# A change to a kernel

A Trainium2 kernel in raw Bass. Each change is traced through the code before it is run; then its result is given, and at the end why.

## The inputs

From the reference program:

~~~python
D_MODEL = 1024
BATCH = 1
SEQ = 512
DEPTH = 2
N_MIXERS = 2
MIX_WIDTH = D_MODEL
X_WIDTH = D_MODEL // 4
N_X_HEADS = 4
X_HEAD_DIM = X_WIDTH // N_X_HEADS
SEQ_MIX_WIDTH = MIX_WIDTH - X_WIDTH
LIN_HEAD_DIM = 128
N_LIN_HEADS = SEQ_MIX_WIDTH // LIN_HEAD_DIM
CONV_WIDTH = 4
CHUNK = 64
SB_HEAD_DIM = 64
N_SB_HEADS = SEQ_MIX_WIDTH // SB_HEAD_DIM
SB_BLOCK = 128
N_MEM = 256
D_FF = 4 * D_MODEL
EPS = 1e-6
N_A_LAYERS = (DEPTH + 1) // 2
N_B_LAYERS = DEPTH // 2
IN_A = 4 * SEQ_MIX_WIDTH + 2 * N_LIN_HEADS + X_WIDTH
IN_B = 3 * SEQ_MIX_WIDTH + X_WIDTH
DEPTH_2 = 1
MEM_LEN = 256
POOL_WIDTH = D_MODEL // 2
POOL_WINDOWS = (2, 4, 8, 16)
POOL_GROUPS = len(POOL_WINDOWS)
POOL_GROUP_WIDTH = POOL_WIDTH // POOL_GROUPS
DIFF_HEADS = 4
DIFF_HEAD_DIM = 64
DIFF_V_DIM = 2 * DIFF_HEAD_DIM
Q_WIDTH = DIFF_HEADS * 2 * DIFF_HEAD_DIM
ATTN_WIDTH = DIFF_HEADS * DIFF_V_DIM
MIX_WIDTH_2 = POOL_WIDTH + ATTN_WIDTH
Q_BLOCK = 128
ROPE_THETA = 10000.0
CROSS_HEADS = 4
NORM_EPS = 1e-6
def setup_inputs(seed=0):
    out = dict(first_inputs(seed))
    for name, value in second_inputs(seed + 1).items():
        if name != "x":
            out[name + "_2"] = value
    return out
def setup_inputs(seed=0):
    import zlib
    import numpy as np
    out = dict(_drawn_inputs(seed))
    spreads = {}
    factors = {'mem_norm': 3.485,
     'dt_bias_a': 8.0,
     'g_mix_2': 8.0,
     'pool_scale_2': 8.0,
     'lambda_q1_2': 8.0,
     'lambda_k1_2': 8.0,
     'lambda_q2_2': 4.113,
     'lambda_k2_2': 8.0,
     'g_subln_2': 34.511,
     'g_cross_2': 8.0,
     'g_mem_2': 8.0,
     'g_mlp_2': 16.411,
     'g_final_2': 8.03}
    for name, (base, spread) in spreads.items():
        noise = np.random.default_rng([zlib.crc32(name.encode()), seed]).standard_normal(out[name].shape)
        drawn = base * np.exp(spread * noise) if base else spread * noise
        out[name] = jnp.asarray(drawn.astype(out[name].dtype))
    for name, factor in factors.items():
        out[name] = (out[name] * factor).astype(out[name].dtype)
    return out
~~~

## The kernel

This version passes the check below. Parts that the changes do not touch are left out, as marked.

~~~python
import numpy as np
import concourse.bass as bass
from concourse import mybir
from contextlib import ExitStack
F32 = mybir.dt.float32
F32R = mybir.dt.float32r
ALU = mybir.AluOpType
ACT = mybir.ActivationFunctionType
AX = mybir.AxisListType
P = 128
S = 512
D = 1024
KD = D // P
NB = S // P
MEM = 256
MB = MEM // P
# ... lines 17 to 19 left out
UC = 256
# ... lines 21 to 23 left out
PHASES = [
    ("A.mem", 2, "act"), ("B.mem", 2, "act"),
    ("A.qkv", 9, "dve"), ("A.memq", 1, "dve"), ("A.bg", 1, "dve"), ("A.gate", 3, "dve"),
# ... lines 27 to 29 left out
    ("C.mem", 8, "act"), ("C.cq", 4, "dve"), ("C.co", 4, "dve"), ("C.mlp", 32, "dve"),
]
U0, NU, KIND = {}, {}, []
for _name, _n, _kind in PHASES:
    U0[_name], NU[_name] = len(KIND), _n
# ... lines 35 to 37 left out
SPLITS = ["mem", "A.in", "A.mix", "A.mlp", "B.in", "B.mix", "B.mlp", "C.in", "C.mix", "mem2", "C.cross", "C.att", "C.mlp"]
SUMS = ["mem", "A.in", "A.post", "A.mlp", "A.post2", "B.in", "B.post", "B.mlp", "B.post2", "C.in", "mem2",
        "C.cross", "C.mlp", "final"]
PARAMS = [("mem_norm", KD), ("pre_mix0", KD), ("pre_mix1", KD), ("post_mix0", KD), ("post_mix1", KD),
# ... lines 42 to 60 left out
DF_OFF = [896, 1024, 512, 0]
DF_WID = [128, 256, 384, 512]
LAM_INIT = 0.8 - 0.6
SEMAPHORES = """
at bc bcast_mm bg bg_tr bt cb_zero const_in conv conv0 df_a df_at df_bc df_exp df_g df_mask df_max
df_nm df_o df_r0 df_ri df_rs df_rt df_s df_sq df_ss df_tr df_w dt_exp dt_pre dtm eg_exp
emptied_act emptied_dve eps first0 first1 first2 first3 gate_silu gated gc_mm head_sc hh hi hi0 hl kbt kn kv_t kv_tr l2rt l2sq
l2ss lam lam_act lo load0 load1 lo0 lt lt_mm lv_p lv_x lv_y lv_yc ma_exp ma_max ma_nm ma_o ma_out ma_p
ma_pt ma_ri ma_s ma_tr mem2_in mem_in0 mem_in1 mem_in2 mem_in3 mixed o_done obc obs ors ort osq oss out_dma
# ... lines 70 to 76 stand in the diff
    with ctx:
        def sb(name, shape, dt=F32, scope=ctx, align=32):
            return scope.enter_context(nc.sbuf_tensor(name, shape, dt, align_bytes=align))
        sems = {}
        for name in SEMAPHORES.split():
            sems[name] = ctx.enter_context(nc.semaphore(name))
        PAR = sb("PAR", [P, NPAR])
        RT = sb("RT", [P, NB])
        RSC = sb("RSC", [P, NB])
# ... lines 86 to 88 left out
        MST = sb("MST", [P, 2, 4, NB])
# ... lines 90 to 93 left out
        HL = sb("HL", [P, KD, S], F32R, align=2048)
        HH = sb("HH", [P, KD, S], F32R)
        XT = sb("XT", [P, KD, S])
        STG = [sb(f"STG{i}", [P, KD, UC]) for i in range(2)]
        WH = [sb(f"WH{i}", [P, KD, UC], F32R) for i in range(2)]
        WL = [sb(f"WL{i}", [P, KD, UC], F32R) for i in range(2)]
        Y = sb("Y", [P, KD, S])
# ... lines 101 to 104 left out
        KT_MEM = [sb(f"KT_MEM{i}", [P, 2, MEM]) for i in range(2)]
        V_MEM = [sb(f"V_MEM{i}", [P, MB, UC]) for i in range(2)]
        PS = ctx.enter_context(nc.psum_tensor("PS", [P, 8, 512], F32))
        PSF = PS[:, :, :].rearrange("p b n -> p (b n)")
        def con(name, width=P):
            return CON[:, CCOL[name]:CCOL[name] + width]
        def par(name, i=0, n=1):
            return PAR[:, PCOL[name] + i:PCOL[name] + i + n]
        def tile(t, i):
            if isinstance(i, int):
                return t[:, i, :]
            return t[:, bass.ds(i, 1), :].rearrange("p a n -> p (a n)")
        with ExitStack() as sc:
# ... lines 118 to 124 stand in the diff
            CX = sb("CX", [P, 2, S], scope=sc)
            BGT = sb("BGT", [12, S], scope=sc)
            SMALL = sb("SMALL", [P, 8, 24], scope=sc)
            RQK = sb("RQK", [P, 2 * NT, NB], scope=sc)
            HS = [sb(f"HS{i}", [P, 8, NB], scope=sc) for i in range(2)]
            ORT = [sb(f"ORT{i}", [P, 2, NB], scope=sc) for i in range(2)]
            ST8 = [sb(f"ST8{i}", [P, P], scope=sc) for i in range(2)]
            VN = [sb(f"VN{i}", [P, P], scope=sc) for i in range(2)]
            TMP = [[sb(f"TMP{i}_{j}", [P, S], scope=sc) for j in range(3)] for i in range(2)]
# ... lines 134 to 147 left out
        with ExitStack() as sc:
# ... lines 149 to 154 left out
            LAM = sb("LAM", [P, 8], scope=sc)
            PA = sb("PA", [P, 2, 16 + S], scope=sc)
            DST = sb("DST", [P, 5, 4 * NB], scope=sc)
            DMX = sb("DMX", [P, 2, 2, NB], scope=sc)
        with ExitStack() as sc:
            CQ = sb("CQ", [P, KD, S], scope=sc)
            MX2 = sb("MX2", [P, KD, MEM], scope=sc)
            MH2 = sb("MH2", [P, KD, MEM], F32R, scope=sc)
            ML2 = sb("ML2", [P, KD, MEM], F32R, scope=sc)
            CK = sb("CK", [P, KD, MEM], scope=sc)
            CV = sb("CV", [P, MB, D], scope=sc)
# ... lines 166 to 197 left out
            return out_
        def run_phase(eng, name, fn):
            for u, pairs in segments(name):
                if pairs is None:
                    fn(u, None, 0)
                else:
                    with eng.Fori(0, pairs) as i:
                        fn(u, i, 2)
                        fn(u + 1, i, 2)
        def emptied(kind, u, j, i=None, step=0):
            return lin(EMPTIED[kind][u] + j + 1, 2 * step, i)
        SQ_BASE = {name: 8 * n for n, name in enumerate(SUMS)}
        NORMS = [n for n in SUMS if not n.startswith("mem")]
        def sums_done(n):
            return SUMS.index(n) + 1
        def bcast_done(n):
            return NORMS.index(n) + 1
        def copies_done(n):
            return sum(1 for x in NORMS[:bcast_done(n)] if x not in POSTS)
        def split_done(q, k):
            return 8 * SPLITS.index(q) + k + 1
        def added(m):
# ... lines 220 to 224 left out
        def _(sp):
            for k in range(0, KD, 2):
                sp.dma_start(STG[0][:, k:k + 2, :].rearrange("p k n -> p (k n)"),
                             ws[0, :, k * UC:(k + 2) * UC]).then_inc(sems[f"first{k // 2}"], 16)
# ... lines 229 to 239 left out
        def _(pool):
# ... lines 241 to 258 left out
            def zero_y(L):
                pool.wait_ge(sems["x_new"], 16 * L + 8)
                pool.memset(Y[:, :, :], 0.0).then_inc(sems["y_zero"], 1)
            sum_squares("mem", MEM)
# ... lines 263 to 289 left out
            pool.wait_ge(sems["x_new"], 32)
# ... lines 291 to 293 left out
            sum_squares("mem2", MEM)
# ... lines 295 to 298 left out
        def _(pe):
            I_ = con("ident")
            def mm(o, l, r, start, stop, **kw):
                return pe.matmul(o, l, r, start=start, stop=stop, **kw)
            def sum_tokens(name, nt=NB):
                m = SQ_BASE[name] + KD - 1
                pe.wait_ge(sems["sqa"], 6 * sums_done(name))
# ... lines 306 to 309 left out
                if before and before[-1] in POSTS:
                    pe.wait_ge(sems["y_scaled"], 8 * POSTS.index(before[-1]) + KD)
# ... lines 312 to 318 left out
            def spread_tokens(name):
                pe.wait_ge(sems["rsc"], sums_done(name))
                for b in range(NB):
                    last = mm(PS[:, 4, b * P:(b + 1) * P], RSC[:, b:b + 1].to_broadcast([P, P]), I_, True, True)
                last.then_inc(sems["bc"], 1)
            def wait_bank(u, j, i=None, step=0):
                if u >= 2:
                    kind = KIND[u - 2]
                    pe.wait_ge(sems[f"emptied_{kind}"], emptied(kind, u - 2, j, i, step))
            def product(u, i, step, xh, xl, split=None, between=None, tiles=2, ready="hl", halfway=None):
                s = u % 2
                pe.wait_ge(sems["lo"], lin(u + 1, step, i))
                def step_k(j, k):
                    bank = PS[:, 2 * s + j, :]
                    wh, wl = WH[s][:, k, j * P:(j + 1) * P], WL[s][:, k, j * P:(j + 1) * P]
                    mm(bank, wh, xh[:, k, :], k == 0, False)
                    mm(bank, wh, xl[:, k, :], False, False)
                    return mm(bank, wl, xh[:, k, :], False, k == KD - 1)
# ... lines 337 to 355 left out
            def projection(name, split=None, norm=None, after=None, halfway=None):
                def fn(u, i, step):
                    r = u - U0[name]
                    first = r == 0 and i is None
                    product(u, i, step, HH, HL,
                            split=(lambda k: split_done(split, k)) if first and split else None,
                            between=(lambda: spread_tokens(norm)) if norm and r == 1 and i is None else None,
                            tiles=1 if name == "A.bg" else 2, halfway=halfway if first else None)
                    if norm and first:
                        sum_tokens(norm)
# ... lines 366 to 368 left out
                if after:
                    after(NU[name] - 1)
            def memory_rows(u, xh, xl, split=None):
                s = u % 2
                if u == 0:
                    for k in range(KD):
                        if k < KD - 2:
                            pe.wait_ge(sems["lo0"], k // 2 + 1)
                        else:
                            pe.wait_ge(sems["lo"], 1)
                        pe.wait_ge(sems["hl"], split_done(split, k))
                        for t in range(MB):
                            bank = PS[:, t, 0:UC]
                            xs = slice(t * P, (t + 1) * P)
                            mm(bank, xh[:, k, xs], WH[0][:, k, :], k == 0, False)
                            mm(bank, xl[:, k, xs], WH[0][:, k, :], False, False)
                            last = mm(bank, xh[:, k, xs], WL[0][:, k, :], False, k == KD - 1)
# ... lines 386 to 395 stand in the diff
                            pe.wait_ge(sems["hl"], split_done(split, k))
                        mm(bank, xh[:, k, xs], WH[s][:, k, :], k == 0, False)
                        mm(bank, xl[:, k, xs], WH[s][:, k, :], False, False)
                        last = mm(bank, xh[:, k, xs], WL[s][:, k, :], False, k == KD - 1)
                    last.then_inc(sems["tile"], 1)
            def memory_attention(a, q, k, v, chunks, dh):
                def scores(h):
                    e = h % 2
                    if h >= 2:
                        pe.wait_ge(sems["ma_exp"], 4 * (4 * a + h - 1))
                    for b in range(NB):
                        for c in range(chunks):
                            last = mm(PSF[:, (4 * e) * 512 + b * MEM:(4 * e) * 512 + (b + 1) * MEM], blk(q(h, c), b), k(h, c),
                                      c == 0, c == chunks - 1)
                    last.then_inc(sems["ma_s"], 1)
                def turn(h):
# ... lines 412 to 415 left out
                    for b in range(NB):
                        for m in range(MB):
                            last = pe.transpose(PS[:, 4 * e + 2 + m, b * P:(b + 1) * P],
                                                PROB[e][:, b * MEM + m * P:b * MEM + (m + 1) * P], I_)
                    last.then_inc(sems["ma_tr"], 1)
                def weigh(h):
                    e = h % 2
                    pe.wait_ge(sems["ma_pt"], 4 * a + h + 1)
                    for c in range(chunks):
                        for m in range(MB):
                            o = PS[e * 64:e * 64 + 64, 4 * e + 2, :] if dh == 64 else PS[:, 4 * e + 2 + c, :]
                            last = mm(o, v(h, c, m), blk(PROBT[e], m, 512), m == 0, m == MB - 1)
# ... lines 428 to 437 left out
            def turn_values(name):
                def fn(r):
                    for j in range(2):
# ... lines 441 to 445 left out
                        for b in range(NB):
                            last = pe.transpose(PS[:, 5 + t % 2, b * P:(b + 1) * P], blk(Y[:, t % 2, :], b), I_)
                        last.then_inc(sems["vtr"], 1)
                return fn
            def mlp(L):
                name = "ABC"[L] + ".mlp"
# ... lines 452 to 458 left out
                with pe.Fori(0, QUARTERS - 1) as q:
                    for r in range(n4):
                        product(ub + 4 + r, q, 8, UPH, UPL, ready="ul",
                                split=(lambda k: lin(32 * L + k + 1, 8, q)) if r == 0 else None)
                    for r in range(n4):
                        product(ub + 8 + r, q, 8, HH, HL)
                for r in range(n4):
                    product(ub + 28 + r, None, 0, UPH, UPL, ready="ul",
                            split=(lambda k: 32 * L + 24 + k + 1) if r == 0 else None)
# ... lines 468 to 470 left out
            def delta_net():
                def per(n, k, e, g):
                    return lin(2 * (k - 1) + e + 1, 2 * n, g)
                with pe.Fori(0, H_LIN // 2) as g:
                    for e in range(2):
                        pe.wait_ge(sems["head_sc"], per(1, 1, e, g))
                        for ty, (o, r) in enumerate([(0, con("tri_le")), (1, I_), (2, I_)]):
# ... lines 478 to 481 left out
                    for e in range(2):
# ... lines 483 to 489 left out
                        for b in range(NB):
                            pe.transpose(PS[:, 4 * e + 3, b * P:(b + 1) * P], blk(KNS[e], b), I_)
# ... lines 492 to 494 left out
                        for b in range(NB):
                            last = pe.transpose(PS[:, 4 * e, b * P:(b + 1) * P], blk(VS[e], b), I_)
                        last.then_inc(sems["rows"], 1)
                    for lv in range(7):
                        for e in range(2):
# ... lines 500 to 502 left out
                            for b in range(NB):
                                last = mm(PS[:, 4 * e + 1, b * P:(b + 1) * P], blk(BT[e], b),
                                          blk(XX[e], b) if lv else I_, True, True)
# ... lines 506 to 548 left out
                    for e in range(2):
                        pe.wait_ge(sems["ors"], per(1, 1, e, g))
                        for b in range(NB):
                            last = mm(PS[:, 4 * e, b * P:(b + 1) * P], ORT[e][:, 1, b:b + 1].to_broadcast([P, P]), I_, True, True)
# ... lines 553 to 618 left out
            def layer_c_mixer():
# ... lines 620 to 632 left out
                def turn(h, r):
# ... lines 634 to 636 left out
                    for j in ((0,), (1, 3), (2,))[r]:
                        for b in range(j, NB):
                            o = SB_OFF[j] + (b - j) * P - 512 * r
                            last = pe.transpose(PS[:, 7, o:o + P], DP0[h % 2][:, DF_OFF[b] + j * P:DF_OFF[b] + (j + 1) * P], I_)
# ... lines 641 to 675 left out
                    for b in range(NB):
                        last = mm(PS[:, 7, NB * h + b:NB * h + b + 1], blk(SQ[:, h, :], b), con("ones")[:, 0:1], True, True)
                last.then_inc(sems["df_ss"], 1)
            def head_factors():
                pe.wait_ge(sems["df_rs"], 3)
                for h in range(4):
                    for b in range(NB):
                        last = mm(PS[:, 4 + h, b * P:(b + 1) * P], COEF[:, NB * h + b:NB * h + b + 1].to_broadcast([P, P]),
                                  I_, True, True)
# ... lines 685 to 704 stand in the diff
            pe.wait_ge(sems["kv_t"], 2)
            def beside_gate(n):
                for t in (2 * n, 2 * n + 1):
                    pe.wait_ge(sems["l2sq"], t + 1)
                    for b in range(NB):
                        last = mm(PS[:, 6, NB * t + b:NB * t + b + 1], blk(SQ[:, t % 4, :], b), con("ones")[:, 0:1], True, True)
                    last.then_inc(sems["l2ss"], 1)
                if n == 0:
                    pe.wait_ge(sems["emptied_dve"], emptied("dve", U0["A.bg"], 1))
                    for b in range(NB):
                        last = pe.transpose(PS[:, 5, b * 12:(b + 1) * 12], blk(BGT[:, :], b), I_[0:12, 0:12])
# ... lines 716 to 725 left out
            memory_attention(0, lambda h, c: MQ[(h % 2) * 64:(h % 2) * 64 + 64, h // 2, :],
                             lambda h, c: KT_MEM[0][(h % 2) * 64:(h % 2) * 64 + 64, h // 2, :],
                             lambda h, c, m: V_MEM[0][:, m, h * 64:h * 64 + 64], 1, 64)
# ... lines 729 to 732 left out
            projection("B.qk", split="B.in", norm="B.in")
# ... lines 734 to 738 left out
            memory_attention(1, lambda h, c: MQB[(h % 2) * 64:(h % 2) * 64 + 64, h // 2, :],
                             lambda h, c: KT_MEM[1][(h % 2) * 64:(h % 2) * 64 + 64, h // 2, :],
                             lambda h, c, m: V_MEM[1][:, m, h * 64:h * 64 + 64], 1, 64)
# ... lines 742 to 745 left out
            projection("C.u", split="C.in", norm="C.in")
# ... lines 747 to 751 left out
            for r in range(4):
                memory_rows(U0["C.mem"] + 2 * r, MH2, ML2, "mem2" if r == 0 else None)
                if r == 0:
                    sum_tokens("mem2", MB)
                memory_rows(U0["C.mem"] + 2 * r + 1, MH2, ML2)
                if r in (1, 2):
                    pr = r - 1
                    pe.wait_ge(sems["emptied_act"], emptied("act", U0["C.mem"] + 2 * pr + 1, 1))
                    if pr:
                        pe.wait_ge(sems["kv_t"], 4)
                    for f in range(4):
                        for t in range(MB):
                            last = pe.transpose(PS[:, 5 + f // 2, (f % 2) * MEM + t * P:(f % 2) * MEM + (t + 1) * P],
                                                Y[:, 2 * pr + t, f * P:(f + 1) * P], I_)
                        if f % 2:
                            last.then_inc(sems["kv_tr"], 1)
            projection("C.cq", split="C.cross", norm="C.cross")
            pe.wait_ge(sems["kv_t"], 6)
# ... lines 770 to 776 left out
        def _(act):
            def A(o, i, f, **kw):
                return act.activation(o, i, f, **kw)
            def split_hi(u, i=None, step=0):
                s = u % 2
                act.wait_ge(sems[f"load{s}"], lin(16 * (u // 2 + s), 8 * step, i))
                if u >= 2:
                    act.wait_ge(sems["tile"], lin(2 * u - 2, 2 * step, i))
                A(WH[s][:, :, :], STG[s][:, :, :], ACT.Copy).then_inc(sems["hi"], 1)
# ... lines 786 to 792 left out
            def operand(q, sums, src, gain, ready, used=None, hh=HH, n=S):
                if used is not None:
                    act.wait_ge(sems["tile"], 2 * used)
                for k in range(KD):
                    ready(k)
                    A(hh[:, k, 0:n], src[:, k, 0:n], ACT.Copy, scale=par(gain, k)).then_inc(sems["hh"], 1)
                    square(sums, k, src[:, k, 0:n], n)
            def root(name, nt=NB):
                act.wait_ge(sems["ss"], sums_done(name))
                A(RT[:, 0:nt], PS[:, 4, 0:nt], ACT.Sqrt, scale=1.0 / D, bias=EPST[:, 0:1]).then_inc(sems["sqrt"], 1)
            def factor(name):
                act.wait_ge(sems["bc"], bcast_done(name))
                A(RS[:, :], PS[:, 4, :], ACT.Copy).then_inc(sems["rs"], 1)
            def units(name, norm=None, evac=None, behind=None, post=None):
                def fn(u, i, step):
                    first = u == U0[name] and i is None
                    if norm and first:
                        root(norm)
                        if u + 2 < UNITS:
                            split_hi(u + 2)
                        factor(norm)
# ... lines 814 to 816 left out
                    if post and u == U0[name] + NU[name] - 1:
                        root(post)
                    if not (norm and first) and u + 2 < UNITS:
                        split_hi(u + 2, i, step)
# ... lines 821 to 823 left out
            def memory_unit(u, dst, norm=None):
                if norm:
                    root(norm, MB)
                    split_hi(u + 2)
                    act.wait_ge(sems["rsc"], sums_done(norm))
                for t in range(MB):
                    act.wait_ge(sems["tile"], 2 * u + t + 1)
                    A(dst(t), PS[:, 2 * (u % 2) + t, 0:UC], ACT.Copy, scale=RSC[:, t:t + 1]).then_inc(sems["emptied_act"], 1)
                if not norm:
                    split_hi(u + 2)
            def mlp(L):
                name = "ABC"[L] + ".mlp"
                sums = ("A.post2", "B.post2", "final")[L]
# ... lines 837 to 840 left out
                for r in range(4):
                    if r == 0:
                        root(name)
                        split_hi(ub + 2)
# ... lines 845 to 847 left out
                    if r:
                        split_hi(ub + r + 2)
                with act.Fori(0, QUARTERS - 1) as q:
                    for r in range(4):
                        split_hi(ub + 4 + r + 2, q, 8)
                    for r in range(4):
                        for j in range(2):
                            up(ub + 8 + r, q, 8, 2 * r + j, j, q)
                        split_hi(ub + 8 + r + 2, q, 8)
                for r in range(4):
                    if r < 3 and ub + 28 + r + 2 < UNITS:
                        split_hi(ub + 28 + r + 2)
                    for k in (2 * r, 2 * r + 1):
                        act.wait_ge(sems["emptied_dve"], emptied("dve", ub + 28 + r, k % 2))
                        square(sums, k, (XT if L == 2 else Y)[:, k, :])
                root(sums)
                if L == 2:
                    factor(sums)
                else:
                    split_hi(ub + 33)
            def out_tile(name, sums):
                def evac(u, i, step, j):
                    k = 2 * (u - U0[name]) + j
                    act.wait_ge(sems["tile"], 2 * u + j + 1)
                    bank = PS[:, 2 * (u % 2) + j, :]
                    square(sums, k, bank)
                    A(Y[:, k, :], bank, ACT.Copy).then_inc(sems["emptied_act"], 1)
                return evac
            def x_new(name, k):
                act.wait_ge(sems["x_new"], 8 * POSTS.index(name) + k + 1)
            def memory_attention(a, dh, dst, scale):
                def soft(h):
# ... lines 880 to 883 left out
                    for b in range(NB):
                        A(PROB[e][:, b * MEM:(b + 1) * MEM], PSF[:, 2048 * e + b * MEM:2048 * e + (b + 1) * MEM], ACT.Exp,
                          scale=scale, bias=MST[:, e, 1, b:b + 1], accum_out=MST[:, e, 2, b:b + 1]).then_inc(sems["ma_exp"], 1)
                def turned(h):
# ... lines 888 to 891 left out
                    A(PROBT[e], PSF[:, 2048 * e + 1024:2048 * e + 2048], ACT.Copy).then_inc(sems["ma_pt"], 1)
                def result(h):
                    e = h % 2
                    act.wait_ge(sems["ma_o"], 4 * a + h + 1)
                    if dh == 64:
                        last = A(dst(h, 0), PS[64 * e:64 * e + 64, 4 * e + 2, :], ACT.Copy)
                    else:
                        for c in range(2):
                            last = A(dst(h, c), PS[:, 4 * e + 2 + c, :], ACT.Copy)
# ... lines 901 to 910 left out
            def mix_hi(q, k, src):
                A(HH[:, k, :], src, ACT.Copy).then_inc(sems["hh"], 1)
            def delta_net():
                def per(n, k, e, g):
                    return lin(2 * (k - 1) + e + 1, 2 * n, g)
                with act.Fori(0, H_LIN // 2) as g:
                    for e in range(2):
                        vt = QKV[:, bass.ds(g * 2 + 12 + e, 1), :].rearrange("p a n -> p (a n)")
                        A(VS[e], vt, ACT.Copy).then_inc(sems["v_copy"], 1)
# ... lines 920 to 925 left out
                    for lv in range(1, 7):
                        for e in range(2):
# ... lines 928 to 930 left out
                            A(YT[e], PS[:, 4 * e + 1, :], ACT.Copy).then_inc(sems["lv_yc"], 1)
# ... lines 932 to 934 left out
                    for e in range(2):
                        act.wait_ge(sems["ow"], per(1, 1, e, g))
                        A(ORT[e][:, 0, :], ORT[e][:, 0, :], ACT.Sqrt, scale=1.0 / P)\
                            .then_inc(sems["ort"], 1)
                    for e in range(2):
                        act.wait_ge(sems["obc"], per(1, 1, e, g))
                        A(BT[e], PS[:, 4 * e, :], ACT.Copy).then_inc(sems["obs"], 1)
                    for e in range(2):
                        act.wait_ge(sems["o_done"], per(1, 1, e, g))
            def stick_breaking():
                def logs(n):
# ... lines 946 to 951 left out
                    A(SP[e], SP[e], ACT.Exp, scale=-1.0).then_inc(sems["sb_e"], 1)
# ... lines 953 to 967 left out
            def pair_out(g):
                act.wait_ge(sems["sb_o"], 2 * g + 2)
                A(HH[:, g, :], PS[:, 6 + g % 2, :], ACT.Copy).then_inc(sems["hh"], 1)
            def values(name, dst):
                def fn(r):
                    for j in range(2):
                        t = 2 * r + j
                        act.wait_ge(sems["vtr"], VIDX[name] + t + 1)
                        A(dst[:, t, :, :].rearrange("p b n -> p (b n)"), PS[:, 5 + t % 2, :], ACT.Copy).then_inc(sems["vrow"], 1)
                return fn
            def value_units(name, dst):
                turned = values(name, dst)
                for r in range(NU[name]):
                    if r:
                        turned(r - 1)
                    split_hi(U0[name] + r + 2)
                turned(NU[name] - 1)
# ... lines 985 to 992 stand in the diff
            act.wait_ge(sems["gains_in"], 16)
            for k in range(0, KD, 2):
                act.wait_ge(sems[f"first{k // 2}"], 16)
                A(WH[0][:, k:k + 2, :], STG[0][:, k:k + 2, :], ACT.Copy).then_inc(sems["hi"] if k == KD - 2 else sems["hi0"], 1)
                act.wait_ge(sems[f"mem_in{k // 2}"], 16)
                for kk in (k, k + 1):
                    A(MH[:, kk, :], MX[:, kk, :], ACT.Copy, scale=par("mem_norm", kk)).then_inc(sems["hh"], 1)
            split_hi(1)
# ... lines 1001 to 1023 stand in the diff
                act.wait_ge(sems["emptied_dve"], emptied("dve", u, j, i, step))
                w = par("conv", 4 * t) if i is None else PAR[:, bass.ds(i * (8 * step) + (PCOL["conv"] + 4 * t), 1)]
                if u > U0["A.qkv"]:
                    act.wait_ge(sems["silu"], lin(t - 1, 2 * step, i))
                A(CONV_ACC[j], CONV_IN[j][:, 0:S], ACT.Copy, scale=w).then_inc(sems["conv0"], 1)
                if j:
                    for jj in range(2):
                        tt = 2 * (u - U0["A.qkv"]) + jj
                        act.wait_ge(sems["conv"], lin(3 * (tt - jj) + 5 + jj, 6 * step, i))
                        A(tile(QKV, tt if i is None else i * (2 * step) + tt), CONV_ACC[jj], ACT.Silu).then_inc(sems["silu"], 1)
            units("A.qkv", norm="A.in", evac=conv_tile)
# ... lines 1035 to 1044 left out
            def decays_1():
                act.wait_ge(sems["bg"], 1)
                A(sm[1], par("a_log", 0, 24), ACT.Exp).then_inc(sems["sc_act"], 1)
                A(sm[5], BG[:, 0:6, :].rearrange("p h b -> p (h b)"), ACT.Exp, scale=-1.0).then_inc(sems["sc_act"], 1)
                act.wait_ge(sems["sc_dve"], 2)
                A(sm[2], sm[2], ACT.Exp, scale=-1.0).then_inc(sems["sc_act"], 1)
                act.wait_ge(sems["sc_act"], 3)
                A(sm[2], sm[2], ACT.Ln, bias=ONE1[:, 0:1]).then_inc(sems["sc_act"], 1)
            def decays_2():
# ... lines 1054 to 1056 left out
                A(SC[:, :, 4, :], gc, ACT.Copy).then_inc(sems["sc_act"], 1)
# ... lines 1058 to 1090 left out
            operand("A.mlp", "A.mlp", XT, "pre_mlp0", lambda k: x_new("A.post", k), used=U0["A.mlp"])
            mlp(0)
            operand("B.in", "B.in", XT, "pre_mix1", lambda k: x_new("A.post2", k), used=U0["B.qk"])
            units("B.qk", norm="B.in")
# ... lines 1095 to 1105 left out
            operand("B.mlp", "B.mlp", XT, "pre_mlp1", lambda k: x_new("B.post", k), used=U0["B.mlp"])
            mlp(1)
            operand("C.in", "C.in", XT, "g_mix", lambda k: x_new("B.post2", k), used=U0["C.u"])
            units("C.u", norm="C.in")
# ... lines 1110 to 1119 left out
            def exponentials(h, c):
# ... lines 1121 to 1126 left out
                for b in range(NB):
                    o, n = DF_OFF[b], DF_WID[b]
                    A((DP1 if c else DP0[h % 2])[:, o:o + n], PSF[:, 1536 * c + o:1536 * c + o + n], ACT.Exp, scale=64 ** -0.5,
# ... lines 1130 to 1135 left out
            for h in range(4):
                for r in range(3):
# ... lines 1138 to 1141 left out
                    A(DAT[:, 512 * r:512 * r + n], PS[:, 7, 0:n], ACT.Copy).then_inc(sems["df_at"], 1)
# ... lines 1143 to 1146 left out
                A(QC[:, h, :], PS[:, 6, :], ACT.Copy)
                A(SQ[:, h, :], PS[:, 6, :], ACT.Square).then_inc(sems["df_sq"], 1)
            act.wait_ge(sems["df_w"], 2)
            A(RMSD, RMSD, ACT.Sqrt, scale=1.0 / P, bias=EPST[:, 0:1]).then_inc(sems["df_rt"], 1)
# ... lines 1151 to 1155 left out
            operand("mem2", "mem2", MX2, "g_mem", lambda k: None, hh=MH2, n=MEM)
            for r in range(4):
                for c in range(2):
                    memory_unit(U0["C.mem"] + 2 * r + c,
                                (lambda t: Y[:, 2 * r + t, c * UC:(c + 1) * UC]) if r < 2 else
                                (lambda t: CV[:, t, 512 * (r - 2) + c * UC:512 * (r - 2) + (c + 1) * UC]),
                                norm="mem2" if r == c == 0 else None)
                if r in (1, 2):
                    for f in range(2):
                        act.wait_ge(sems["kv_tr"], 2 + 2 * (r - 1) + f + 1)
                        A(CK[:, 4 * (r - 1) + 2 * f:4 * (r - 1) + 2 * f + 2, :].rearrange("p f n -> p (f n)"),
                          PS[:, 5 + f, :], ACT.Copy).then_inc(sems["kv_t"], 1)
            operand("C.cross", "C.cross", XT, "g_cross",
                    lambda k: act.wait_ge(sems["emptied_dve"], emptied("dve", U0["C.out"] + k // 2, k % 2)), used=U0["C.mem"])
            units("C.cq", norm="C.cross")
# ... lines 1171 to 1176 left out
            operand("C.mlp", "C.mlp", XT, "g_mlp",
# ... lines 1178 to 1180 left out
        def _(dve):
# ... lines 1182 to 1185 left out
            def split_lo(u, i=None, step=0):
                s = u % 2
                dve.wait_ge(sems["hi"], lin(u + 1, step, i))
                tt(WL[s][:, :, :], STG[s][:, :, :], WH[s][:, :, :].bitcast(F32), ALU.subtract).then_inc(sems["lo"], 1)
            def operand_lo(q, src, gain, hh=HH, hl=HL, n=S, k0=0, k1=KD):
                for k in range(k0, k1):
                    dve.wait_ge(sems["hh"], split_done(q, k))
                    stt(hl[:, k, 0:n], src[:, k, 0:n], par(gain, k), hh[:, k, 0:n].bitcast(F32), ALU.mult, ALU.subtract)\
                        .then_inc(sems["hl"], 1)
            def invert(name, nt=NB):
                dve.wait_ge(sems["sqrt"], sums_done(name))
                dve.reciprocal(RSC[:, 0:nt], RT[:, 0:nt]).then_inc(sems["rsc"], 1)
            def units(name, norm=None, evac=None, behind=None, post=False):
                def fn(u, i, step):
                    first = u == U0[name] and i is None
                    if norm and first:
                        invert(norm)
                        split_lo(u + 2)
                        dve.wait_ge(sems["rs"], copies_done(norm))
# ... lines 1205 to 1208 left out
                    if not (norm and first) and u + 2 < UNITS and not (post and u == U0[name] + NU[name] - 1):
                        split_lo(u + 2, i, step)
# ... lines 1211 to 1213 left out
            def scaled_to(dst, name):
                def evac(u, i, step, j):
                    t = 2 * (u - U0[name]) + j
                    o = dst(t) if i is None else dst(i * (2 * step) + t)
                    tt(o, PS[:, 2 * (u % 2) + j, :], RS[:, :], ALU.mult).then_inc(sems["emptied_dve"], 1)
                return evac
            def add_to(dst, name):
                def evac(u, i, step, j):
                    k = 2 * (u - U0[name]) + j
                    tt(dst[:, k, :], dst[:, k, :], PS[:, 2 * (u % 2) + j, :], ALU.add).then_inc(sems["emptied_dve"], 1)
                return evac
            def mlp(L):
                name = "ABC"[L] + ".mlp"
                ub = U0[name]
                dst = XT if L == 2 else Y
                def up(u, i, step, t, j):
                    m = lin(32 * L + 8 * ((u - ub) // 8) + t, step, i)
                    bank = PS[:, 2 * (u % 2) + j, :]
                    dve.wait_ge(sems["tile"], lin(2 * u + j + 1, 2 * step, i))
                    stt(RR[:, t % 2, :], bank, 0.0, RS[:, :], ALU.max, ALU.mult).then_inc(sems["emptied_dve"], 1)
# ... lines 1234 to 1238 left out
                def down(u, i, step, t, j):
                    dve.wait_ge(sems["tile"], lin(2 * u + j + 1, 2 * step, i))
                    tt(dst[:, t, :], dst[:, t, :], PS[:, 2 * (u % 2) + j, :], ALU.add).then_inc(sems["emptied_dve"], 1)
                for r in range(4):
                    if r == 0:
                        invert(name)
                        split_lo(ub + 2)
# ... lines 1246 to 1248 left out
                    if r:
                        split_lo(ub + r + 2)
                if L < 2:
                    dve.wait_ge(sems["y_zero"], L + 1)
                with dve.Fori(0, QUARTERS - 1) as q:
                    for r in range(4):
                        for j in range(2):
                            down(ub + 4 + r, q, 8, 2 * r + j, j)
                        split_lo(ub + 4 + r + 2, q, 8)
                    for r in range(4):
                        for j in range(2):
                            up(ub + 8 + r, q, 8, 2 * r + j, j)
                        split_lo(ub + 8 + r + 2, q, 8)
                for r in range(4):
                    for j in range(2):
                        down(ub + 28 + r, None, 0, 2 * r + j, j)
                    if r < 3 and ub + 28 + r + 2 < UNITS:
                        split_lo(ub + 28 + r + 2)
            def post_and_operand(post, gain, q, gain_in, u_next):
                invert(post)
                dve.wait_ge(sems["bc"], bcast_done(post))
                if post in ("A.post", "B.post"):
                    dve.wait_ge(sems["emptied_act"], emptied("act", U0[post[0] + ".out"] + 3, 1))
                n = 8 * POSTS.index(post)
                for k in range(KD + 2):
                    if k < KD:
                        stt(Y[:, k, :], Y[:, k, :], par(gain, k), PS[:, 4, :], ALU.mult, ALU.mult).then_inc(sems["y_scaled"], 1)
                    if 1 <= k <= KD:
                        dve.wait_ge(sems["y_scaled"], n + k)
                        tt(XT[:, k - 1, :], XT[:, k - 1, :], Y[:, k - 1, :], ALU.add).then_inc(sems["x_new"], 1)
                    if k >= 2:
                        operand_lo(q, XT, gain_in, k0=k - 2, k1=k - 1)
                split_lo(u_next)
            def memory_attention(a, scale, beside=None):
                def top(h):
# ... lines 1284 to 1289 left out
                    dve.tensor_scalar(MST[:, e, 1, :], MST[:, e, 0, :], -scale, None, ALU.mult).then_inc(sems["ma_nm"], 1)
                def normalise(h):
# ... lines 1292 to 1297 left out
                    tt(p, p, MST[:, e, 3, :].unsqueeze(2).to_broadcast([P, NB, MEM]), ALU.mult).then_inc(sems["ma_p"], 1)
# ... lines 1299 to 1309 left out
            def delta_net():
# ... lines 1311 to 1314 left out
                with dve.Fori(0, H_LIN // 2) as g:
# ... lines 1316 to 1318 left out
                    for e in range(2):
                        dve.wait_ge(sems["bcast_mm"], per(1, 1, e, g))
                        dve.wait_ge(sems["head_sc"], per(1, 1, e, g))
                        bank = lambda o: PS[:, 4 * e + o, :]
                        tt(KNS[e], row(6, e, g), bank(2), ALU.mult).then_inc(sems["kn"], 1)
                        dve.wait_ge(sems["eg_exp"], per(1, 1, e, g))
                        for b in range(NB):
                            last = dve.tensor_scalar(blk(DT[e], b), blk(bank(0), b), HS[e][:, 4, b:b + 1], 0.0,
# ... lines 1327 to 1329 left out
                        tt(KBT[e], KNS[e], bank(1), ALU.mult).then_inc(sems["kbt"], 1)
                    for e in range(2):
                        bank = lambda o: PS[:, 4 * e + o, :]
                        dve.wait_ge(sems["dt_exp"], per(1, 1, e, g))
                        dve.wait_ge(sems["lt_mm"], per(1, 1, e, g))
                        tt(LT[e], bank(1), DT[e], ALU.mult).then_inc(sems["lt"], 1)
# ... lines 1336 to 1339 left out
                        tt(AT[e], bank(2), DT[e], ALU.mult).then_inc(sems["at"], 1)
# ... lines 1341 to 1344 left out
                        tt(blocks(RK[e]), blocks(bank(3)), per_block(HS[e][:, 5, :]), ALU.mult)
                        tt(blocks(KDC[e]), blocks(bank(3)), per_block(HS[e][:, 6, :]), ALU.mult).then_inc(sems["rk"], 1)
                        tt(blocks(row(12, e, g)), blocks(bank(0)), per_block(HS[e][:, 1, :]), ALU.mult).then_inc(sems["rv"], 1)
# ... lines 1348 to 1431 left out
                return evac
            dve.wait_ge(sems["gains_in"], 16)
            for k in range(0, KD, 2):
                if k == KD - 2:
                    dve.wait_ge(sems["hi"], 1)
                else:
                    dve.wait_ge(sems["hi0"], k // 2 + 1)
                ks = slice(k, k + 2)
                tt(WL[0][:, ks, :], STG[0][:, ks, :], WH[0][:, ks, :].bitcast(F32), ALU.subtract)\
# ... lines 1441 to 1454 stand in the diff
                r = u - U0["A.qkv"]
                if r:
                    dve.wait_ge(sems["conv"], lin(6 * r - 1 + j, 6 * step, i))
                tt(CONV_IN[j][:, 3:3 + S], PS[:, 2 * (u % 2) + j, :], RS[:, :], ALU.mult).then_inc(sems["emptied_dve"], 1)
                if j:
                    for tap in range(1, 4):
                        for jj in range(2):
                            tj = 2 * (u - U0["A.qkv"]) + jj
                            if tap == 1:
# ... lines 1464 to 1470 left out
            units("A.qkv", norm="A.in", evac=conv_tile)
# ... lines 1472 to 1524 left out
            units("B.qk", norm="B.in", evac=qk_tile)
# ... lines 1526 to 1537 left out
            for n in range(2):
                dve.tensor_tensor_reduce(out=PA[:, n, 64:128], in0=par(("lq1", "lq2")[n], 0, 64), in1=par(("lk1", "lk2")[n], 0, 64),
                                         scale=1.0, scalar=0.0, op0=ALU.mult, op1=ALU.add, accum_out=LAM[:, n:n + 1])\
# ... lines 1541 to 1543 left out
            def pool_windows(g):
# ... lines 1545 to 1552 left out
                for lv in range(g + 1):
                    dve.wait_ge(sems["pool_s"], before + lv)
                    dst = PA[:, lv % 2, :]
                    sh = 2 ** lv
                    tt(dst[:, 16:16 + S], src[:, 16:16 + S], src[:, 16 - sh:16 - sh + S], ALU.add).then_inc(sems["pool_s"], 1)
                    src = dst
# ... lines 1559 to 1576 left out
            units("C.u", norm="C.in", evac=scaled_to(lambda t: UT[:, t, 16:16 + S], "C.u"))
# ... lines 1578 to 1643 left out
            units("C.out", evac=add_to(XT, "C.out"))
            operand_lo("mem2", MX2, "g_mem", MH2, ML2, MEM)
            for r in range(4):
                if r == 0:
                    invert("mem2", MB)
                split_lo(U0["C.mem"] + 2 * r + 2)
                split_lo(U0["C.mem"] + 2 * r + 3)
            operand_lo("C.cross", XT, "g_cross")
            units("C.cq", norm="C.cross", evac=scaled_to(lambda t: CQ[:, t, :], "C.cq"))
# ... lines 1653 to 1655 left out
            units("C.co", evac=add_to(XT, "C.co"))
            operand_lo("C.mlp", XT, "g_mlp")
# ... lines 1658 to 1660 left out
            for k in range(KD):
                stt(Y[:, k, :], XT[:, k, :], par("g_final", k), RS[:, :], ALU.mult, ALU.mult).then_inc(sems["out_ready"], 1)
def kernel(**inputs):
# ... lines 1664 to 1667 left out
    def unit(w, c0, r0=0):
        return w[r0:r0 + D, c0:c0 + UC].reshape(KD, P, UC).transpose(1, 0, 2).reshape(P, KD * UC)
    ws = np.zeros((UNITS, P, KD * UC), f)
    def place(name, w, c0=0, r0=0, at=0, n=None):
        for r in range(NU[name] if n is None else n):
            ws[U0[name] + at + r] = unit(w, c0 + UC * r, r0)
    def place_mlp(name, up, down):
        for q in range(QUARTERS):
            place(name, up, c0=D * q, at=8 * q, n=4)
            place(name, down, r0=D * q, at=8 * q + 4, n=4)
    wa, wb, wc = a["w_in_a"][0], a["w_in_b"][0], a["w_in_2"][0]
    place("A.mem", a["w_mem_kv"][0])
    place("B.mem", a["w_mem_kv"][1])
    place("A.qkv", wa)
    place("A.gate", wa, 3 * W)
    ws[U0["A.bg"]].reshape(P, KD, UC)[:, :, 0:12] = wa[:, 4 * W:4 * W + 12].reshape(KD, P, 12).transpose(1, 0, 2)
# ... lines 1684 to 1696 left out
    place("C.mem", a["w_ckv_2"][0])
# ... lines 1698 to 1745 left out
    arrays = {"weights": ws, "x_t": turned(a["x"][0]), "mem_t": turned(a["mem"][0]), "mem2_t": turned(a["mem_2"][0]),
# ... lines 1747 to 1753 left out
~~~

## The check

Each version is built for the chip and then run in the instruction-level simulator with its race detector on. The run must end, and the outputs must be finite and agree with the reference within bounds. A version can fail by a data race, a semaphore race, a deadlock, NaN or inf, wrong values, a read of memory that it has not written, or a refusal by the build. The simulator fills memory that was never written with NaN and refuses most reads of bytes that still belong to an earlier tile. The race detector takes semaphore waits and drains, with what follows from them, as order. Queue order serves between TensorE's matmuls and transposes, except in the row-tile case below; on another engine it does not order a compute instruction's write after an earlier compute instruction's read, whatever the distance. It also counts as data races, when nothing orders them, two engines on one PSUM bank and 32-partition quadrant, reads included; two matmuls from different row tiles of one tiling mode into one bank and quadrant; and two Pool instructions in which different Q7 cores both read or both write the same 16 partitions, the cores being counted from each operand's start partition. A wait on an engine's compute instruction covers its earlier compute instructions. Most reads of SBUF or PSUM bytes last written under another tensor's name are refused, padding included.

## Change 1, to the kernel above

~~~diff
--- before.py
+++ after.py
@@ -70,7 +70,7 @@
 out_ready ow par_in gains_in pool_mm pool_s pool_z q_scaled qd rcnt_in rk rope_cos rope_done rope_in
 rope_mm rope_sin rows rq rs rsc rv sb_a sb_az sb_cap sb_e sb_l sb_m sb_o sb_rc sb_sp sb_t sb_z
 sc_act sc_dve sc_o sc_ws sig silu sq sqa sqrt ss st tile u_mm u_sb uh ul v_copy vn vrow vtr w_sb
-x_in x_new y_scaled y_zero
+x_in0 x_in1 x_new y_scaled y_zero
 """
 def program(nc, ws, xt_in, memt_in, memt2_in, par_in, con_in, rope_in, rcnt_in, out):
     ctx = ExitStack()
@@ -118,7 +118,7 @@
             MX = sb("MX", [P, KD, MEM], scope=sc)
             MH = sb("MH", [P, KD, MEM], F32R, scope=sc)
             ML = sb("ML", [P, KD, MEM], F32R, scope=sc)
-            KR = sb("KR", [P, MB, UC], scope=sc)
+            KR = [sb(f"KR{L}", [P, MB, UC], scope=sc) for L in range(2)]
         with ExitStack() as sc:
             QKV = sb("QKV", [P, 3 * NT, S], scope=sc)
             MQ = sb("MQ", [P, 2, S], scope=sc)
@@ -386,10 +386,13 @@
                             if k == KD - 1:
                                 last.then_inc(sems["tile"], 1)
                     return
+                early = u < U0["A.qkv"]
                 pe.wait_ge(sems["lo"], u + 1)
                 for t in range(MB):
-                    wait_bank(u, t)
-                    bank = PS[:, 2 * s + t, 0:UC]
+                    if not early:
+                        wait_bank(u, t)
+                    c0 = u // 2 * UC if early else 0
+                    bank = PS[:, 2 * s + t, c0:c0 + UC]
                     xs = slice(t * P, (t + 1) * P)
                     for k in range(KD):
                         if split is not None and t == 0:
@@ -685,20 +688,18 @@
                     last.then_inc(sems["df_bc"], 1)
             def turn_keys(L):
                 pe.wait_ge(sems["emptied_act"], emptied("act", U0["AB"[L] + ".mem"], 1))
-                if L:
-                    pe.wait_ge(sems["kv_t"], 1)
                 for f in range(2):
                     for t in range(MB):
-                        last = pe.transpose(PS[:, 5, f * MEM + t * P:f * MEM + (t + 1) * P], KR[:, t, f * P:(f + 1) * P], I_)
+                        last = pe.transpose(PS[:, 5 + L, f * MEM + t * P:f * MEM + (t + 1) * P], KR[L][:, t, f * P:(f + 1) * P], I_)
                 last.then_inc(sems["kv_tr"], 1)
             um = U0["A.mem"]
             memory_rows(um, MH, ML, "mem")
             memory_rows(um + 1, MH, ML)
+            memory_rows(um + 2, MH, ML)
             pe.wait_ge(sems["const_in"], 16)
             sum_tokens("mem", MB)
-            memory_rows(um + 2, MH, ML)
+            memory_rows(um + 3, MH, ML)
             turn_keys(0)
-            memory_rows(um + 3, MH, ML)
             projection("A.qkv", split="A.in", norm="A.in", halfway=lambda: turn_keys(1))
             projection("A.memq")
             projection("A.bg")
@@ -985,8 +986,9 @@
             act.dma_start(PAR[:, 0:P], par_in[:, 0:P]).then_inc(sems["gains_in"], 16)
             for k in range(0, KD, 2):
                 act.dma_start(MX[:, k:k + 2, :], memt_in[:, k:k + 2, :]).then_inc(sems[f"mem_in{k // 2}"], 16)
+            for k in range(0, KD, 4):
+                act.dma_start(XT[:, k:k + 4, :], xt_in[:, k:k + 4, :]).then_inc(sems[f"x_in{k // 4}"], 16)
             act.dma_start(CON[:, :], con_in).then_inc(sems["const_in"], 16)
-            act.dma_start(XT[:, :, :], xt_in).then_inc(sems["x_in"], 16)
             act.dma_start(PAR[:, P:NPAR], par_in[:, P:NPAR]).then_inc(sems["par_in"], 16)
             act.wait_ge(sems["eps"], 2)
             A(WARM[:, :], EPST[:, :], ACT.Sqrt)
@@ -1001,23 +1003,33 @@
             for k in range(KD):
                 square("mem", k, MX[:, k, :], MEM)
             def stream_hi(k0, k1):
+                act.wait_ge(sems[f"x_in{k0 // 4}"], 16)
                 for k in range(k0, k1):
                     A(HH[:, k, :], XT[:, k, :], ACT.Copy, scale=par("pre_mix0", k)).then_inc(sems["hh"], 1)
             um = U0["A.mem"]
-            act.wait_ge(sems["x_in"], 16)
-            stream_hi(0, 2)
-            memory_unit(um, lambda t: KR[:, t, :], norm="mem")
-            stream_hi(2, 4)
-            memory_unit(um + 1, lambda t: V_MEM[0][:, t, :])
+            def memory_tiles(u, dst):
+                for t in range(MB):
+                    act.wait_ge(sems["tile"], 2 * u + t + 1)
+                    A(dst[:, t, :], PS[:, 2 * (u % 2) + t, (u // 2) * UC:(u // 2 + 1) * UC], ACT.Copy,
+                      scale=RSC[:, t:t + 1]).then_inc(sems["emptied_act"], 1)
+            split_hi(um + 2)
+            stream_hi(0, 4)
+            split_hi(um + 3)
             stream_hi(4, KD)
+            root("mem", MB)
+            act.wait_ge(sems["rsc"], sums_done("mem"))
+            memory_tiles(um, KR[0])
+            memory_tiles(um + 1, V_MEM[0])
+            split_hi(um + 4)
+            memory_tiles(um + 2, KR[1])
             act.wait_ge(sems["kv_tr"], 1)
             A(KT_MEM[0][:, :, :].rearrange("p f n -> p (f n)"), PS[:, 5, :], ACT.Copy).then_inc(sems["kv_t"], 1)
-            memory_unit(um + 2, lambda t: KR[:, t, :])
-            memory_unit(um + 3, lambda t: V_MEM[1][:, t, :])
+            memory_tiles(um + 3, V_MEM[1])
+            split_hi(um + 5)
             for k in range(KD):
                 square("A.in", k, XT[:, k, :])
             act.wait_ge(sems["kv_tr"], 2)
-            A(KT_MEM[1][:, :, :].rearrange("p f n -> p (f n)"), PS[:, 5, :], ACT.Copy).then_inc(sems["kv_t"], 1)
+            A(KT_MEM[1][:, :, :].rearrange("p f n -> p (f n)"), PS[:, 6, :], ACT.Copy).then_inc(sems["kv_t"], 1)
             act.wait_ge(sems["par_in"], 16)
             def conv_tile(u, i, step, j):
                 t = 2 * (u - U0["A.qkv"]) + j
@@ -1441,14 +1453,14 @@
                     .then_inc(sems["lo"] if k == KD - 2 else sems["lo0"], 1)
                 operand_lo("mem", MX, "mem_norm", MH, ML, MEM, k, k + 2)
             split_lo(1)
-            dve.wait_ge(sems["const_in"], 16)
+            split_lo(2)
+            operand_lo("A.in", XT, "pre_mix0", k1=4)
+            split_lo(3)
+            operand_lo("A.in", XT, "pre_mix0", k0=4)
             invert("mem", MB)
-            split_lo(2)
-            operand_lo("A.in", XT, "pre_mix0", k1=2)
-            split_lo(3)
-            operand_lo("A.in", XT, "pre_mix0", k0=2)
             split_lo(4)
             split_lo(5)
+            dve.wait_ge(sems["const_in"], 16)
             dve.wait_ge(sems["par_in"], 16)
             dve.wait_ge(sems["cb_zero"], 2)
             def conv_tile(u, i, step, j):
~~~

### Trace

1. Hunks in order.
- Semaphores: `x_in` is replaced by `x_in0` and `x_in1`.
- SBUF: `KR` becomes two tensors, `KR0` and `KR1`, each MB*UC fp32 = 2048 bytes per partition.
- `memory_rows`: for `u < U0["A.qkv"]` (units 0 to 3) `wait_bank` is skipped. Columns become `c0 = u // 2 * UC`, in banks 2*s+t of PS.
- `turn_keys`: the `kv_t` wait goes, the output moves to bank 5+L, and the source becomes `KR[L]`. PE order is now unit 0, 1, 2, `sum_tokens`, unit 3, `turn_keys(0)`.
- ACT DMAs: XT loads in two halves, placed ahead of CON.
- ACT body: new order of splits and streams, then `root`, then `memory_tiles` for units 0 to 3. The second key copy reads bank 6.
- DVE body: `split_lo(2)` and `split_lo(3)` with the A.in operand now run before `invert("mem", MB)`. The `const_in` wait moves later.

2. XT halves. `stream_hi(0, 4)` waits `x_in0 >= 16` and reads k 0..3. `stream_hi(4, KD)` waits `x_in1 >= 16` and reads k 4..7. Each semaphore has one DMA, so 16 means that half has landed. DVE reads XT[k] in `operand_lo` after `hh >= split_done("A.in", k)`, which ACT raises after its own wait. The later `square("A.in", k, ...)` on ACT follows both waits. This closes for the printed readers. Any use of `x_in` in the Pool or sync lines is left out.

3. Could the new order deadlock? ACT `split_hi(2)` needs `tile >= 2`, from unit 0. `split_hi(3)` needs `tile >= 4`, from unit 1, whose operands come from `split_hi(1)` and `split_lo(1)`. DVE `split_lo(2)` needs `hi >= 3`; its A.in part for k 0..3 needs `stream_hi(0, 4)`, which ACT runs before `split_hi(3)`; `split_lo(3)` needs `hi >= 4`. PE unit 2 needs `lo >= 3` and unit 3 needs `lo >= 4`. `sum_tokens` needs `const_in` and `sqa`, and ACT's squares come before the streams. `root` waits `ss >= 1` and raises `sqrt`; DVE `invert` answers with `rsc`. ACT `split_hi(4)` waits `tile >= 2*4-2 = 6`, from unit 2, already issued. `turn_keys(0)` needs `emptied_act >= 2`, from `memory_tiles(um)`. No cycle shows in these lines.

4. Do units 2 and 3 destroy the sums of units 0 and 1, which are still unread? Unit 0 uses banks 0 and 1, columns 0:256; unit 2 uses the same banks, columns 256:512. Unit 2's first matmul has start true, which clears `has_written` over the whole bank. The Trainium skill's PSUM page says that only bits are cleared and bytes outside the output stay. Unit 0's groups are closed by then: its last matmul comes earlier on PE. The values of columns 0:256 therefore survive. Units 1 and 3 in banks 2 and 3 behave likewise.

5. Who else is on banks 0 and 1 while unit 2 writes? The first ACT read is `memory_tiles(um, KR[0])`, behind `root("mem", MB)`, which waits `ss >= 1`. That increment comes from the token sum, issued on PE after `memory_rows(um + 2, MH, ML)`. A wait on an engine's compute instruction covers its earlier compute instructions, so unit 2's writes are complete before ACT touches banks 0 and 1. This pair is ordered.

6. The same question for banks 2 and 3. PE runs `memory_rows(um + 3, MH, ML)` after `sum_tokens`. Its waits are `pe.wait_ge(sems["lo"], u + 1)`, i.e. `lo >= 4`, and nothing else, because `early` is true and `wait_bank` is skipped. For t=0 it writes PS[:, 2, 256:512], and for t=1 PS[:, 3, 256:512], on all 128 partitions, 24 matmuls each.
ACT runs `memory_tiles(um + 1, V_MEM[0])`. For t=0 it waits `tile >= 2*1+0+1 = 3` and reads PS[:, 2, 0:256]; for t=1 it waits `tile >= 4` and reads PS[:, 3, 0:256]. Both counts are reached by unit 1. Unit 3's increments take `tile` from 6 to 7 and 8.

7. Is there another path that orders step 6's pair?
- Read before write: unit 3 would have to wait on something ACT raises after the read. `lo = 4` comes from DVE `split_lo(3)`, which waits `hi >= 4`, from ACT `split_hi(um + 3)`, issued before `root` and before every `memory_tiles`. No.
- Write before read: ACT would have to wait on something PE raises after unit 3. Before the read it waits `ss >= 1` (before unit 3), `rsc >= 1` (DVE `invert`, behind `sqrt` and splits that do not involve unit 3) and `tile >= 3`. `split_hi(um + 4)` comes after the read and asks only for 6. No.
- Before the change, `wait_bank(3, t)` asked for `emptied_act` of unit 1's tile t, which closed exactly this pair. The diff removes it.
The columns are disjoint, but the check counts a bank and quadrant shared by two engines, and the Trainium skill's PSUM page says disjoint columns of one bank × quadrant still collide.

8. Could timing keep them apart? DVE runs `invert` after `split_lo(3)`, so by the time ACT has `rsc` the `lo >= 4` condition already holds and PE is free to run unit 3 straight after the token sum. Unit 3's 48 matmuls stand beside ACT's two short unit-0 copies and then the unit-1 copies. Overlap on bank 2 or 3 is likely, and no wait prevents it.

9. Remaining places. Unit 4 of A.qkv waits `emptied("act", 2, j)`, i.e. 5 and 6, which follow all reads of banks 0 and 1; unit 5 waits 7 and 8 for banks 2 and 3. ACT's order of increments (units 0, 1, 2, 3) matches these numbers. `turn_keys(1)` waits `emptied_act >= 6`, which is `memory_tiles(um + 2, KR[1])`. It writes bank 6 while ACT may read bank 5: different banks. The `beside_gate` sums in bank 6 come behind `pe.wait_ge(sems["kv_t"], 2)`. KR0 and KR1 are separate names, each written by ACT before its transpose; their growth is 2048 bytes in a scope smaller than the QKV one. DVE's `invert` reads RT, not CON, so the moved `const_in` wait costs nothing there.

10. Weighing. The value path, counts and liveness hold on the printed lines. The one fault is unit 3's TensorE writes to banks 2 and 3 against ACT's reads of unit 1 in the same banks and quadrants, with no wait either way. The token sum was placed to protect banks 0 and 1, and nothing does the same for banks 2 and 3. The forecast is a data race by PSUM bank conflict.

Verdict before the run: it fails with a data race (chance of passing: 5 in 100).

### Result

The version failed with a data race.

~~~text
PsumBankConflict: PSUM bank conflict (core 0): Activation READ(PS) and the earlier PE WRITE(PS) both use PSUM bank 2, partitions 0-31, and nothing orders them: the earlier instruction is PE instruction #172 and engine Activation is only synchronized with PE instructions through #148.
Prior Instruction I-633 :  PE Matmult out=[dt.float32@PS_set+1280:[[4096, 128], [1, 256]]] in=[dt.float32r@WL1_set+1792:[[2048, 128], [1, 256]], dt.float32r@MH_set+1792:[[2048, 128], [1, 128]]] start_tensor_calc=False stop_tensor_calc=True tile_size=(128, 128) tile_position=(0, 0)  update:S[tile]++1
Current Instruction I-8080 : ACT Activation wait:S[tile]>=3 out=[dt.float32@V_MEM0_set:[[512, 128], [1, 256]]] in=[dt.float32@PS_set+1024:[[4096, 128], [1, 256]], 0, dt.float32@RSC_set:[[4, 128], [1, 1]], 0] func=ActivationFunctionType.Copy  update:S[emptied_act]++1
~~~

## Trying a fix

Step 6 found it. PE #172, writing `PS_set+1280`, ends unit 3's 24 matmuls for t=0, #149 to #172; Activation reads unit 1 at `PS_set+1024`, ordered only through #148. Moving `sum_tokens` behind unit 3 makes `ss` order all four units and keeps them consecutive.

~~~diff
--- before.py
+++ after.py
@@ -697,7 +697,7 @@
             memory_rows(um + 1, MH, ML)
             memory_rows(um + 2, MH, ML)
+            memory_rows(um + 3, MH, ML)
             pe.wait_ge(sems["const_in"], 16)
             sum_tokens("mem", MB)
-            memory_rows(um + 3, MH, ML)
             turn_keys(0)
             projection("A.qkv", split="A.in", norm="A.in", halfway=lambda: turn_keys(1))
~~~

`root("mem", MB)` waits `ss >= 1`, now raised after unit 3, so every `memory_tiles` read follows all writes to banks 0 to 3. No cycle appears: unit 3 needs `lo >= 4`, and `split_hi(um + 3)` and `split_lo(3)` both precede `root` and `invert`. No count changes. The remaining risk is a second fault around `turn_keys`, bank 6 or the left-out Pool and sync lines; the printed waits make that unlikely. Chance of passing: 88 in 100.

The patched version passed the check.

The run confirms that no wait named in the forecast closes a cycle and that no second fault shows in the simulator; the patched version was not run on a chip. It cures the fault. It gives up the overlap of unit 3's matmuls with the token sum's answer and ACT's first copies. The forecast's "all writes to banks 0 to 3" holds for units 0 to 3 alone; units 4 and 5 write there later, behind `wait_bank`.

## Why change 1 failed

The rule comes from the check's text and the Trainium skill's PSUM page: two engines on one bank and quadrant collide even at disjoint columns, so some wait has to order them. Before change 1, `wait_bank` made unit 3 wait for unit 1's `emptied_act`. A chip would be harmed whenever the accesses overlap: error 1004 and wrong reads (not run).

The trace in hindsight. The trace's forecast was right, in bank and in wait. Step 7 has one false clause: `invert` is "behind `sqrt` and splits that do not involve unit 3". `split_lo(3)`, unit 3's own weight split, stands before `invert("mem", MB)`. It waits for `hi >= 4`, not for unit 3's matmuls, so the conclusion holds, and step 8 states the order correctly. Steps 3 and 5 rested on left-out lines for the `sqa` and `ss` increments; the failing run's sync through #148, 24 before #172, likely confirms step 5's order, and the patched version relies on that same order for unit 3. Step 8's overlap in time remains not run.

To carry over. When a change drops a PSUM bank-release wait because the new columns are disjoint, check for each later TensorE write that another wait orders it against the other engine's reads and writes of the same bank and quadrant, or that the banks or the quadrants differ.
